# A change to a kernel

A Trainium2 kernel in Tile. Each change is traced through the code before it is run; then its result is given, and at the end why.

## The inputs

From the reference program:

~~~python
D_MODEL = 1024
BATCH = 1
SEQ = 512
DEPTH = 2
N_A_LAYERS = DEPTH // 2
N_B_LAYERS = DEPTH - N_A_LAYERS
CHUNK = 128
A_WIDTH = D_MODEL
A_GROUPS = 8
A_GROUP_DIM = A_WIDTH // A_GROUPS
HEAD_DIM = 64
N_Q_HEADS = D_MODEL // HEAD_DIM
N_KV_HEADS = 4
GQA_GROUP = N_Q_HEADS // N_KV_HEADS
WINDOW = 128
BLOCK = 128
D_FF = 2816
CONV_WIDTH = 3
PLE_DIM = 256
EPS = 1e-6
kernel_name = "yoco_gmlp_swa_sink_hybrid"
_drawn_inputs = setup_inputs
def setup_inputs(seed: int = 0) -> dict:
    key = jax.random.key(seed)
    ks = jax.random.split(key, 26)
    f32 = jnp.float32
    def nrm(k, shape, scale):
        return jax.random.normal(k, shape, f32) * scale
    def gain(k, shape):
        return 1.0 + 0.02 * jax.random.normal(k, shape, f32)
    d = D_MODEL
    return {
        "x": nrm(ks[0], (BATCH, SEQ, d), 1.0),
        "p": nrm(ks[1], (DEPTH, BATCH, SEQ, PLE_DIM), 1.0),
        "norm_mix": gain(ks[2], (DEPTH, d)),
        "norm_ffn": gain(ks[3], (DEPTH, d)),
        "norm_ple": gain(ks[4], (DEPTH, d)),
        "norm_kv": gain(ks[5], (d,)),
        "norm_final": gain(ks[6], (d,)),
        "a_w_in": nrm(ks[7], (N_A_LAYERS, d, 2 * A_WIDTH), d ** -0.5),
        "a_norm_v": gain(ks[8], (N_A_LAYERS, A_WIDTH)),
        "a_w_s": nrm(ks[9], (N_A_LAYERS, A_GROUPS, CHUNK, CHUNK), CHUNK ** -0.5),
        "a_b_s": 1.0 + nrm(ks[10], (N_A_LAYERS, A_GROUPS, CHUNK), 0.02),
        "a_w_out": nrm(ks[11], (N_A_LAYERS, A_WIDTH, d), A_WIDTH ** -0.5),
        "w_kv": nrm(ks[12], (d, 2 * N_KV_HEADS * HEAD_DIM), d ** -0.5),
        "b_w_q": nrm(ks[13], (N_B_LAYERS, d, N_Q_HEADS * HEAD_DIM), d ** -0.5),
        "b_sinks": nrm(ks[14], (N_B_LAYERS, N_Q_HEADS), 0.5),
        "b_w_o": nrm(ks[15], (N_B_LAYERS, N_Q_HEADS * HEAD_DIM, d), (N_Q_HEADS * HEAD_DIM) ** -0.5),
        "f_w_up": nrm(ks[16], (DEPTH, d, 2 * D_FF), d ** -0.5),
        "f_conv_w": nrm(ks[17], (DEPTH, CONV_WIDTH, 2 * D_FF), CONV_WIDTH ** -0.5),
        "f_conv_b": nrm(ks[18], (DEPTH, 2 * D_FF), 0.01),
        "f_w_down": nrm(ks[19], (DEPTH, D_FF, d), D_FF ** -0.5),
        "ple_w_in": nrm(ks[20], (DEPTH, PLE_DIM, d), PLE_DIM ** -0.5),
        "ple_w_gate": nrm(ks[21], (DEPTH, d, d), d ** -0.5),
        "ple_b_gate": nrm(ks[22], (DEPTH, d), 0.01),
    }
def setup_inputs(seed=0):
    import zlib
    import numpy as np
    out = dict(_drawn_inputs(seed))
    spreads = {}
    factors = {'norm_mix': 3.428,
     'norm_ffn': 3.746,
     'norm_ple': 64.0,
     'norm_kv': 8.0,
     'norm_final': 7.486,
     'a_norm_v': 7.98,
     'a_b_s': 5.419,
     'b_sinks': 22.768,
     'f_conv_b': 7.294,
     'ple_b_gate': 64.0}
    for name, (base, spread) in spreads.items():
        noise = np.random.default_rng([zlib.crc32(name.encode()), seed]).standard_normal(out[name].shape)
        drawn = base * np.exp(spread * noise) if base else spread * noise
        out[name] = __import__('jax').numpy.asarray(drawn.astype(out[name].dtype))
    for name, factor in factors.items():
        out[name] = (out[name] * factor).astype(out[name].dtype)
    return out
~~~

## The kernel

This version passes the check below. Lines that stand in the diff are not repeated here, as marked.

~~~python
from contextlib import ExitStack
import concourse.bass as bass
import concourse.tile as tile
from concourse import mybir
from concourse._compat import with_exitstack
from concourse.masks import make_identity
F32 = mybir.dt.float32
F32R = mybir.dt.float32r
AF = mybir.ActivationFunctionType
ALU = mybir.AluOpType
P = 128
D = 1024
S = 512
KD = D // P
NC = S // P
FF = 2816
NJ = FF // P
PARTS = [(0, 8), (8, 15), (15, 22)]
SLOTS = 9
HEADS = 16
HD = 64
GROUPS = 4
# ... lines 23 to 28 stand in the diff
    ("norm_mix", 2 * KD), ("norm_ffn", 2 * KD), ("norm_ple", 2 * KD), ("norm_kv", KD),
    ("norm_final", KD), ("a_norm_v", KD), ("conv_w", 2 * 3 * 2 * NJ), ("conv_b", 2 * 2 * NJ),
    ("ple_b_gate", 2 * KD),
]:
    VEC[_name] = _at
    _at += _n
# ... lines 35 to 40 stand in the diff
    const = ctx.enter_context(tc.tile_pool(name="const", bufs=1))
    hp = ctx.enter_context(tc.tile_pool(name="hp", bufs=1))
    xp = ctx.enter_context(tc.tile_pool(name="xp", bufs=1))
    ap = ctx.enter_context(tc.tile_pool(name="arena", bufs=1))
# ... lines 45 to 58 stand in the diff
    def plan_ffn(l):
        for i, (j0, j1) in enumerate(PARTS):
            if i == 0:
                plan_cols(t["w_up"][l], j1, KD)
            else:
                plan_cols(t["w_up"][l, j0 + 1 : j1], j1 - j0 - 1, KD)
# ... lines 65 to 99 stand in the diff
            src = raws[i][:, lo : lo + n]
            nc.scalar.copy(wh[:, :n], src)
            nc.vector.tensor_sub(wl[:, :n], src, wh[:, :n].bitcast(F32))
            ready[u] = (wh, wl, n)
            state["unit"] += 1
    def take():
        u = state["next"]
# ... lines 107 to 114 stand in the diff
            parts += [(wh, wl, j * cols) for j in range(n // cols)]
        assert len(parts) == kk
        return parts
    def mm3(ps, parts, xs, c0, n=P, first=True, last=True):
        for k, ((wh, wl, off), (xh, xl)) in enumerate(zip(parts, xs)):
            a, b = off + c0, off + c0 + n
            st = first and k == 0
            en = last and k == len(parts) - 1
# ... lines 123 to 170 stand in the diff
    def split(src, hi, lo):
        nc.scalar.copy(hi, src)
        nc.vector.tensor_sub(lo, src, hi.bitcast(F32))
    def xtiles(pool, pre, tags):
        res = []
        for k in range(KD):
            hi = pool.tile([P, S], F32R, tag=f"{tags}h{k}", name=f"{pre}h{k}")
            lo = pool.tile([P, S], F32R, tag=f"{tags}l{k}", name=f"{pre}l{k}")
            res.append((hi, lo))
        return res
    class Norm:
        def __init__(self, name, gains):
# ... lines 183 to 191 stand in the diff
                self.acc = sq
            else:
# ... lines 194 to 199 stand in the diff
            std = tp.tile([P, S], F32, tag="sq", name=f"{self.name}std")
            nc.scalar.activation(std, ps, AF.Sqrt, bias=eps)
            r = tp.tile([P, S], F32, tag="rstd", name=f"{self.name}rstd")
            nc.vector.reciprocal(r, std)
            return r
        def rstd_tok(self):
            ps = psum(f"{self.name}mst")
            for c in range(NC):
                nc.tensor.matmul(ps[:, c : c + 1], self.acc[:, c * P : (c + 1) * P], ones[:, 0:1],
                                 start=True, stop=True)
            std = tp.tile([P, NC], F32, tag="stdt", bufs=1, name=f"{self.name}stdt")
            nc.scalar.activation(std, ps[:, :NC], AF.Sqrt, bias=eps)
# ... lines 212 to 217 stand in the diff
        for c in range(4):
            parts = chunk(256, kk)
            for j in range(2):
                m = 2 * c + j
                ps = psum(f"d{m}")
                mm3(ps, parts, xs, j * P)
                nc.vector.tensor_add(h[m], h[m], ps)
                if norm is not None:
                    norm.take(m)
    def ffn(l, norm, nxt):
        xs = norm.xs[0][0]
        rstds = []
        def up(j):
            parts = chunk(256, KD)
            cs = []
            for s in range(2):
                ps = psum(f"up{j}_{s}")
                mm3(ps, parts, xs, s * P)
                if not rstds:
                    rstds.append(norm.rstd())
                hs = tp.tile([P, S], F32, tag="hs", name=f"hs{j}_{s}")
                nc.vector.tensor_mul(hs, ps, rstds[0])
                col = s * NJ + j
                cw = [v("conv_w", (l * 3 + i) * 2 * NJ + col) for i in range(3)]
                c = tp.tile([P, S], F32, tag=f"c{s}", name=f"c{j}_{s}")
                nc.scalar.activation(c, hs, AF.Identity, bias=v("conv_b", l * 2 * NJ + col), scale=cw[2])
                nc.vector.scalar_tensor_tensor(c[:, 1:], hs[:, : S - 1], cw[1], c[:, 1:], op0=ALU.mult, op1=ALU.add)
                nc.vector.scalar_tensor_tensor(c[:, 2:], hs[:, : S - 2], cw[0], c[:, 2:], op0=ALU.mult, op1=ALU.add)
                cs.append(c)
            a = tp.tile([P, S], F32, tag="sg", name=f"a{j}")
            nc.scalar.activation(a, cs[0], AF.Silu)
            nc.vector.tensor_mul(a, a, cs[1])
            hi = ap.tile([P, S], F32R, tag=f"ah{j % SLOTS}", name=f"ah{j}")
            lo = ap.tile([P, S], F32R, tag=f"al{j % SLOTS}", name=f"al{j}")
            split(a, hi, lo)
            return hi, lo
        act = [up(0)]
        pe = None
        for i, (j0, j1) in enumerate(PARTS):
            act += [up(j) for j in range(j0 + 1, j1)]
            last = j1 == NJ
            if last:
                pe = ple_in(l)
            nact = [] if last else [up(j1)]
            dense_add(act, j1 - j0, nxt if last else None)
            act = nact
        return pe
    def ple_in(l):
        pw = chunk(S, 2)
        px = [(a[:, o : o + S], b[:, o : o + S]) for a, b, o in pw]
        pe = []
        for c in range(2):
            parts = chunk(256, 4)
            for q in range(2):
                pq = mp.tile([P, 2, S], F32, tag=f"m{2 * c + q}", name=f"pe{c}_{q}")
                for j in range(2):
                    ps = psum(f"pin{c}_{q}_{j}")
                    mm3(ps, parts[2 * q : 2 * q + 2], px, j * P)
                    nc.scalar.copy(pq[:, j, :], ps)
                    pe.append(pq[:, j, :])
        return pe
    def ple(l, norm, nxt, pe):
        xs = norm.xs[0][0]
        rstd = None
        for c in range(4):
            parts = chunk(256, KD)
            for j in range(2):
                m = 2 * c + j
                ps = psum(f"gate{m}")
                mm3(ps, parts, xs, j * P)
                if rstd is None:
                    rstd = norm.rstd()
                z = tp.tile([P, S], F32, tag="hs", name=f"z{m}")
                nc.vector.tensor_mul(z, ps, rstd)
                sg = tp.tile([P, S], F32, tag="sg", name=f"gs{m}")
                nc.scalar.activation(sg, z, AF.Sigmoid, bias=v("ple_b_gate", l * KD + m))
                nc.vector.tensor_mul(sg, sg, pe[m])
# ... lines 295 to 316 stand in the diff
    nc.vector.reciprocal(rv, rv)
    for c in range(NC):
        nc.vector.tensor_scalar_mul(zv[c], zv[c], rv[:, c : c + 1])
    us = []
    for c in range(4):
        parts = chunk(256, KD)
        for j in range(2):
            m = 2 * c + j
            ps = psum(f"u{m}")
            mm3(ps, parts, xs, j * P)
            z = tp.tile([P, S], F32, tag="hs", name=f"uz{m}")
            nc.vector.tensor_mul(z, ps, rstd)
            u = tp.tile([P, S], F32, tag="sg", name=f"u{m}")
            nc.scalar.activation(u, z, AF.Gelu_apprx_tanh)
            sp = psum(f"s{m}")
            for b in range(NC):
                nc.tensor.matmul(sp[:, b * P : (b + 1) * P], zv[b][:, m * P : (m + 1) * P], wsT[:, m, :],
                                 start=True, stop=True)
            s = tp.tile([P, S], F32, tag="c0", name=f"s{m}")
            nc.vector.scalar_tensor_tensor(
                s.rearrange("p (b t) -> p b t", b=NC), sp.rearrange("p (b t) -> p b t", b=NC), v("a_norm_v", m),
                bS[:, m : m + 1, :].to_broadcast([P, NC, P]), op0=ALU.mult, op1=ALU.add)
            nc.vector.tensor_mul(u, u, s)
            hi = ap.tile([P, S], F32R, tag=f"ah{m}", name=f"ush{m}")
            lo = ap.tile([P, S], F32R, tag=f"al{m}", name=f"usl{m}")
            split(u, hi, lo)
            us.append((hi, lo))
    nf = Norm("nf0", [(xp, "x", gain("norm_ffn", 0))])
    dense_add(us, KD, nf)
    npl = Norm("np0", [(xp, "x", gain("norm_ple", 0))])
    pe = ffn(0, nf, npl)
# ... lines 348 to 457 stand in the diff
    def rows(w):
        return w.reshape(w.shape[0] // P, P, w.shape[1]).transpose(1, 0, 2)
    def cols(w, n=256):
        r = rows(w)
        return r.reshape(P, r.shape[1], -1, n).transpose(2, 0, 1, 3).reshape(w.shape[1] // n, P, -1)
    def per_feature(x):
        return x.reshape(-1, P).T
    o = {}
    o["xT"] = a["x"][0].T.reshape(KD, P, S)
    o["pT"] = np.stack([rows(a["p"][l, 0].T) for l in range(2)])
    o["vec"] = np.concatenate(
        [per_feature(a[n]) for n in ("norm_mix", "norm_ffn", "norm_ple", "norm_kv", "norm_final", "a_norm_v",
                                     "f_conv_w", "f_conv_b", "ple_b_gate")], axis=1)
    o["wsT"] = a["a_w_s"][0].transpose(2, 0, 1)
    o["b_s"] = a["a_b_s"][0].reshape(-1)
    o["sinks"] = a["b_sinks"][0]
    o["w_u"] = cols(a["a_w_in"][0][:, :D])
    o["w_v"] = cols(a["a_w_in"][0][:, D:])
    o["w_out"] = cols(a["a_w_out"][0])
    up = []
    for l in range(2):
        w = a["f_w_up"][l]
        g, u = (rows(x).reshape(P, KD, NJ, P) for x in (w[:, :FF], w[:, FF:]))
        up.append(np.stack([g, u], axis=3).transpose(2, 0, 1, 3, 4).reshape(NJ, P, -1))
    o["w_up"] = np.stack(up)
    o["w_down"] = np.stack([cols(a["f_w_down"][l]) for l in range(2)])
    o["w_pin"] = np.stack([cols(a["ple_w_in"][l]).reshape(2, 2, P, -1).transpose(0, 2, 1, 3).reshape(2, P, -1)
                           for l in range(2)])
    o["w_gate"] = np.stack([cols(a["ple_w_gate"][l]) for l in range(2)])
    o["w_kv"] = cols(a["w_kv"])
    o["w_q"] = cols(a["b_w_q"][0])
    o["w_o"] = cols(a["b_w_o"][0])
    return {k: np.ascontiguousarray(x) for k, x in o.items()}
def kernel(**inputs):
    import numpy as np
    import concourse.bacc as bacc
    from concourse.bass_utils import run_bass_kernel_spmd
    nc = bacc.Bacc("TRN2", target_bir_lowering=False, num_devices=1)
    arrays, args = {}, {}
    for name, a in _layout(inputs).items():
        arrays[f"in_{name}"] = a
        args[name] = nc.dram_tensor(f"in_{name}", a.shape, mybir.dt.from_np(a.dtype), kind="ExternalInput").ap()
    out = nc.dram_tensor("out_0", (KD, P, S), F32, kind="ExternalOutput").ap()
    with tile.TileContext(nc) as tc:
        tile_yoco(tc, args, out)
    r = run_bass_kernel_spmd(nc, [arrays], core_ids=[0])
    y = np.asarray(r.results[0]["out_0"])
    return np.ascontiguousarray(y.reshape(D, S).T).reshape(1, S, D)
~~~

## The check

Each version is built for the chip and then run in the instruction-level simulator with its race detector on. The run must end, and the outputs must be finite and agree with the reference within bounds. A version can fail by a data race, a semaphore race, a deadlock, NaN or inf, wrong values, a read of memory that it has not written, or a refusal by the build. The simulator fills memory that was never written with NaN and refuses most reads of bytes that still belong to an earlier tile. Tile gives a tile its slot at its first write; tiles of one tag take their slots in the order in which the code first writes them, while other ready work may be reordered; a deadlock over slots is found when the kernel is built.

## Change 1, to the kernel above

~~~diff
--- before.py
+++ after.py
@@ -23,6 +23,7 @@
 GQ = HEADS // GROUPS
 EPS = 1e-6
 FAR = 1e37
+FILL = {2: (1, 0), 3: (1, 1), 5: (2, 0), 7: (2, 1), 9: (3, 0), 11: (3, 1)}
 VEC = {}
 _at = 0
 for _name, _n in [
@@ -35,6 +36,7 @@
 NVEC = _at
 UNIT = 1024
 WBUFS = 4
+FIRST = [(0, 2), (2, 4), (4, 8)]
 @with_exitstack
 def tile_yoco(ctx: ExitStack, tc: tile.TileContext, t, out: bass.AP):
     nc = tc.nc
@@ -45,14 +47,18 @@
     wp = ctx.enter_context(tc.tile_pool(name="wp", bufs=1))
     mp = ctx.enter_context(tc.tile_pool(name="mp", bufs=1))
     tp = ctx.enter_context(tc.tile_pool(name="tp", bufs=2))
-    mmp = ctx.enter_context(tc.tile_pool(name="mmp", bufs=4, space=bass.MemoryType.PSUM))
-    scp = ctx.enter_context(tc.tile_pool(name="scp", bufs=1, space=bass.MemoryType.PSUM))
+    mmp = ctx.enter_context(tc.tile_pool(name="mmp", bufs=8, space=bass.MemoryType.PSUM))
     def psum(name):
         return mmp.tile([P, S], F32, tag="mm", name=name)
     pieces = []
-    def plan(ap_, n, cols, keep=False):
-        m = n if n <= UNIT else (n // cols + 1) // 2 * cols
-        pieces.append((ap_, n, [(0, m), (m, n - m)] if m < n else [(0, n)], keep))
+    def plan(ap_, n, cols, own=None):
+        if own and len(own) > 1:
+            m = n // len(own)
+            cuts = [(q * m, m) for q in range(len(own))]
+        else:
+            m = n if n <= UNIT else (n // cols + 1) // 2 * cols
+            cuts = [(0, m), (m, n - m)] if m < n else [(0, n)]
+        pieces.append((ap_, n, cuts, own))
     def plan_cols(w, n_chunks, kk, cols=256, k0=0):
         for c in range(n_chunks):
             plan(w[c, :, k0 * cols : (k0 + kk) * cols], kk * cols, cols)
@@ -65,35 +71,49 @@
             if i + 1 < len(PARTS):
                 plan_cols(t["w_up"][l, j1 : j1 + 1], 1, KD)
             else:
-                plan(t["pT"][l], 2 * S, S, keep=True)
+                plan(t["pT"][l], 2 * S, S, own=[(mp, "m4", "m5")])
                 plan_cols(t["w_pin"][l], 2, 4)
             plan_cols(t["w_down"][l], 4, j1 - j0, k0=j0)
-    plan_cols(t["w_v"], 4, KD)
+    for k0, k1 in FIRST:
+        plan(t["w_v"][0, :, k0 * 256 : k1 * 256], (k1 - k0) * 256, 256)
+    plan_cols(t["w_v"][1:], 3, KD)
     plan_cols(t["w_u"], 4, KD)
     plan_cols(t["w_out"], 4, KD)
     plan_ffn(0)
     plan_cols(t["w_gate"][0], 4, KD)
-    plan_cols(t["w_kv"], 2, KD)
-    plan_cols(t["w_q"], 4, KD)
+    plan_cols(t["w_kv"][0:1], 1, KD)
+    plan_cols(t["w_q"][0:1], 1, KD)
+    plan_cols(t["w_kv"][1:2], 1, KD)
+    plan_cols(t["w_q"][1:4], 3, KD)
     plan_cols(t["w_o"], 4, KD)
     plan_ffn(1)
-    plan_cols(t["w_gate"][1], 4, KD)
-    units = [(i, lo, n) for i, (_, _, cuts, _) in enumerate(pieces) for lo, n in cuts]
+    plan_cols(t["w_gate"][1], 2, KD)
+    free = [j % SLOTS for j in range(NJ, NJ + 8)]
+    for c in range(2):
+        plan(t["w_gate"][1, 2 + c], 2 * UNIT, 256,
+             own=[(ap, f"ah{q}", f"al{q}") for q in free[4 * c : 4 * c + 4]])
+    units = [(i, q, lo, n) for i, p in enumerate(pieces) for q, (lo, n) in enumerate(p[2])]
     raws, ready = {}, {}
-    state = {"raw": 0, "unit": 0, "next": 0}
+    state = {"raw": 0, "unit": 0, "next": 0, "tags": [0, 1, 2], "turn": 0, "pt": 0}
+    def load(upto):
+        while state["raw"] < min(upto, len(pieces)):
+            j = state["raw"]
+            a, m = pieces[j][:2]
+            tags = state["tags"]
+            r = wp.tile([P, 2 * UNIT], F32, tag=f"r{tags[state['turn'] % len(tags)]}", bufs=1, name=f"wraw{j}")
+            state["turn"] += 1
+            nc.sync.dma_start(r[:, :m], a)
+            raws[j] = r
+            state["raw"] += 1
     def pump(upto):
         while state["unit"] < min(upto, len(units)):
-            i, lo, n = units[state["unit"]]
-            while state["raw"] <= i:
-                j = state["raw"]
-                a, m = pieces[j][:2]
-                r = wp.tile([P, 2 * UNIT], F32, tag="wraw", bufs=3, name=f"wraw{j}")
-                nc.sync.dma_start(r[:, :m], a)
-                raws[j] = r
-                state["raw"] += 1
+            i, q, lo, n = units[state["unit"]]
+            load(i + 1)
             u = state["unit"]
-            if pieces[i][3]:
-                wh, wl = (mp.tile([P, UNIT], F32R, tag=f"m{s}", name=f"keep{u}_{s}") for s in (4, 5))
+            own = pieces[i][3]
+            if own:
+                pool, *tags = own[q]
+                wh, wl = (pool.tile([P, n], F32R, tag=tg, name=f"own{u}_{tg}") for tg in tags)
             else:
                 wh = wp.tile([P, UNIT], F32R, tag="wh", bufs=WBUFS, name=f"wh{u}")
                 wl = wp.tile([P, UNIT], F32R, tag="wl", bufs=WBUFS, name=f"wl{u}")
@@ -107,8 +127,8 @@
         pump(u + 1)
         state["next"] += 1
         return ready.pop(u)
-    def chunk(cols, kk):
-        pump(state["next"] + WBUFS)
+    def chunk(cols, kk, ahead=WBUFS):
+        pump(state["next"] + ahead)
         parts = []
         while len(parts) < kk:
             wh, wl, n = take()
@@ -123,48 +143,29 @@
             nc.tensor.matmul(ps, wh[:, a:b], xh, start=st, stop=False)
             nc.tensor.matmul(ps, wh[:, a:b], xl, start=False, stop=False)
             nc.tensor.matmul(ps, wl[:, a:b], xh, start=False, stop=en)
-    def mm3t(ps, xs, parts, c0, n, tok):
-        last = len(parts) - 1
+    def mm3t(ps, xs, parts, c0, n, tok, first=True, last=True):
         for k, ((wh, wl, off), (xh, xl)) in enumerate(zip(parts, xs)):
             a, b = off + c0, off + c0 + n
             s = slice(tok * P, (tok + 1) * P)
-            nc.tensor.matmul(ps, xh[:, s], wh[:, a:b], start=k == 0, stop=False)
+            st = first and k == 0
+            en = last and k == len(parts) - 1
+            nc.tensor.matmul(ps, xh[:, s], wh[:, a:b], start=st, stop=False)
             nc.tensor.matmul(ps, xl[:, s], wh[:, a:b], start=False, stop=False)
-            nc.tensor.matmul(ps, xh[:, s], wl[:, a:b], start=False, stop=k == last)
+            nc.tensor.matmul(ps, xh[:, s], wl[:, a:b], start=False, stop=en)
     vec = const.tile([P, NVEC], F32, name="vec")
-    nc.scalar.dma_start(vec, t["vec"])
+    nc.sync.dma_start(vec, t["vec"])
     def v(name, i):
         c = VEC[name] + i
         return vec[:, c : c + 1]
-    h = []
-    for k in range(KD):
-        hk = hp.tile([P, S], F32, tag=f"h{k}", name=f"h{k}")
-        nc.sync.dma_start(hk, t["xT"][k])
-        h.append(hk)
-    pump(2)
+    h = [hp.tile([P, S], F32, tag=f"h{k}", name=f"h{k}") for k in range(KD)]
+    for i, (k0, k1) in enumerate(FIRST):
+        load(i + 1)
+        for k in range(k0, k1):
+            nc.sync.dma_start(h[k], t["xT"][k])
     ones = const.tile([P, P], F32, name="ones")
     nc.vector.memset(ones, 1.0 / D)
     eps = const.tile([P, 1], F32, name="eps")
     nc.vector.memset(eps, EPS)
-    ident = const.tile([P, P], F32, name="ident")
-    make_identity(nc, ident)
-    dist = const.tile([P, 2 * P], F32, name="dist")
-    nc.gpsimd.iota(dist, pattern=[[-1, 2 * P]], base=P, channel_multiplier=1,
-                   allow_small_or_imprecise_dtypes=True)
-    nc.gpsimd.affine_select(out=dist, in_=dist, pattern=[[-1, 2 * P]], compare_op=ALU.is_ge,
-                            fill=FAR, base=P, channel_multiplier=1)
-    nc.gpsimd.affine_select(out=dist, in_=dist, pattern=[[1, 2 * P]], compare_op=ALU.is_ge,
-                            fill=FAR, base=-1, channel_multiplier=-1)
-    wsT = mp.tile([P, 8, P], F32, tag="m4", name="wsT")
-    nc.scalar.dma_start(wsT, t["wsT"])
-    bS = mp.tile([P, 8, P], F32, tag="m5", name="bS")
-    nc.scalar.dma_start(bS.rearrange("p a b -> p (a b)"), t["b_s"].partition_broadcast(P))
-    sink = const.tile([P, HEADS], F32, name="sink")
-    nc.scalar.dma_start(sink, t["sinks"].partition_broadcast(P))
-    sink8 = const.tile([P, HEADS], F32, name="sink8")
-    nc.vector.tensor_scalar_mul(sink8, sink, 8.0)
-    nc.gpsimd.affine_select(out=wsT, in_=wsT, pattern=[[0, 8], [1, P]], compare_op=ALU.is_ge,
-                            fill=0.0, base=0, channel_multiplier=-1)
     def split_scaled(src, g, hi, lo):
         nc.scalar.activation(hi, src, AF.Copy, scale=g)
         nc.vector.scalar_tensor_tensor(lo, src, g, hi.bitcast(F32), op0=ALU.mult, op1=ALU.subtract)
@@ -183,9 +184,10 @@
             self.name = name
             self.xs = [(xtiles(pool, f"{name}{i}", tags), g) for i, (pool, tags, g) in enumerate(gains)]
             self.acc = None
-        def take(self, k):
-            for xs, g in self.xs:
-                split_scaled(h[k], g(k), *xs[k])
+        def split(self, k, i):
+            xs, g = self.xs[i]
+            split_scaled(h[k], g(k), *xs[k])
+        def square(self, k):
             sq = tp.tile([P, S], F32, tag="sq", name=f"{self.name}sq{k}")
             nc.scalar.activation(sq, h[k], AF.Square)
             if self.acc is None:
@@ -194,6 +196,9 @@
                 acc = tp.tile([P, S], F32, tag="acc", name=f"{self.name}acc{k}")
                 nc.gpsimd.tensor_add(acc, self.acc, sq)
                 self.acc = acc
+        def take(self, k):
+            self.split(k, 0)
+            self.square(k)
         def rstd(self):
             ps = psum(f"{self.name}ms")
             nc.tensor.matmul(ps, ones, self.acc, start=True, stop=True)
@@ -212,6 +217,8 @@
             r = tp.tile([P, NC], F32, tag="rstdt", bufs=1, name=f"{self.name}rstdt")
             nc.vector.reciprocal(r, std)
             return r
+    def slope(hd):
+        return 2.0 ** (-8.0 * (hd + 1) / HEADS)
     def gain(name, l=0):
         return lambda k: v(name, l * KD + k)
     def dense_add(xs, kk, norm, take_next=True):
@@ -295,22 +302,56 @@
                 nc.vector.tensor_add(h[m], h[m], sg)
                 nxt.take(m)
     n0 = Norm("n0", [(xp, "x", gain("norm_mix", 0))])
+    xs = n0.xs[0][0]
+    vps = [psum(f"v0_{c}") for c in range(NC)]
+    for k0, k1 in FIRST:
+        parts = chunk(256, k1 - k0, ahead=1)
+        for k in range(k0, k1):
+            n0.split(k, 0)
+        for k in range(k0, k1):
+            for c in range(NC):
+                mm3t(vps[c][:, :256], xs[k : k + 1], parts[k - k0 : k - k0 + 1], 0, 256, c, k == 0, k == KD - 1)
     for k in range(KD):
-        n0.take(k)
-    xs = n0.xs[0][0]
+        n0.square(k)
+    ident = const.tile([P, P], F32, name="ident")
+    make_identity(nc, ident)
+    far = const.tile([P, 2 * P], F32, name="far")
+    nc.gpsimd.iota(far, pattern=[[1, 2 * P]], base=-P, channel_multiplier=-1,
+                   allow_small_or_imprecise_dtypes=True)
+    nc.gpsimd.affine_select(out=far, in_=far, pattern=[[-1, 2 * P]], compare_op=ALU.is_ge,
+                            fill=-FAR, base=P, channel_multiplier=1)
+    nc.gpsimd.affine_select(out=far, in_=far, pattern=[[1, 2 * P]], compare_op=ALU.is_ge,
+                            fill=-FAR, base=-1, channel_multiplier=-1)
+    qscale = const.tile([P, KD], F32, name="qscale")
+    for hd in range(HEADS):
+        nc.gpsimd.memset(qscale[hd % 2 * HD : (hd % 2 + 1) * HD, hd // 2 : hd // 2 + 1], 1.0 / (8.0 * slope(hd)))
+    wsT = mp.tile([P, 8, P], F32, tag="m4", name="wsT")
+    nc.scalar.dma_start(wsT, t["wsT"])
+    bS = mp.tile([P, 8, P], F32, tag="m5", name="bS")
+    nc.scalar.dma_start(bS.rearrange("p a b -> p (a b)"), t["b_s"].partition_broadcast(P))
+    sink = const.tile([P, HEADS], F32, name="sink")
+    nc.scalar.dma_start(sink, t["sinks"].partition_broadcast(P))
+    nc.gpsimd.affine_select(out=wsT, in_=wsT, pattern=[[0, 8], [1, P]], compare_op=ALU.is_ge,
+                            fill=0.0, base=0, channel_multiplier=-1)
     rt = n0.rstd_tok()
-    rstd = n0.rstd()
     zv = [mp.tile([P, D], F32, tag=f"m{c}", name=f"zv{c}") for c in range(NC)]
     ssv = const.tile([P, NC, 4], F32, name="ssv")
+    rstd = None
     for q in range(4):
-        parts = chunk(256, KD)
+        if q:
+            parts = chunk(256, KD)
         for c in range(NC):
-            ps = psum(f"v{q}_{c}")
-            mm3t(ps[:, :256], xs, parts, 0, 256, c)
+            if q:
+                ps = psum(f"v{q}_{c}")
+                mm3t(ps[:, :256], xs, parts, 0, 256, c)
+            else:
+                ps = vps[c]
             z = zv[c][:, q * 256 : (q + 1) * 256]
             nc.scalar.activation(z, ps[:, :256], AF.Gelu_apprx_tanh, scale=rt[:, c : c + 1])
             sq = tp.tile([P, S], F32, tag="sq", name=f"vsq{q}_{c}")
             nc.scalar.activation(sq[:, :256], z, AF.Square, accum_out=ssv[:, c, q : q + 1])
+        if q == 0:
+            rstd = n0.rstd()
     rv = const.tile([P, NC], F32, name="rv")
     nc.vector.tensor_reduce(rv, ssv, axis=mybir.AxisListType.X, op=ALU.add)
     nc.scalar.activation(rv, rv, AF.Sqrt, bias=eps, scale=1.0 / D)
@@ -348,110 +389,215 @@
     nm = Norm("n1", [(ap, "a", gain("norm_kv")), (xp, "x", gain("norm_mix", 1))])
     ple(0, npl, nm, pe)
     xkv, xq = nm.xs[0][0], nm.xs[1][0]
-    rt = nm.rstd_tok()
-    rstd = nm.rstd()
-    kds = [mp.tile([P, 2, S], F32, tag=f"m{j}", name=f"kd{j}") for j in range(2)]
-    kd = [kds[g // 2][:, g % 2, :] for g in range(GROUPS)]
+    at = ctx.enter_context(tc.tile_pool(name="at", bufs=1))
+    kh = [mp.tile([P, 2, S], F32R, tag=f"m{j}", name=f"kh{j}") for j in range(2)]
+    kl = [mp.tile([P, 2, S], F32R, tag=f"m{2 + j}", name=f"kl{j}") for j in range(2)]
+    sides = [slice(0, HD), slice(HD, P)]
     parts = chunk(256, KD)
+    kps = []
     for j in range(2):
         ps = psum(f"k{j}")
         mm3(ps, parts, xkv, j * P)
+        kps.append(ps)
+        for k in range(4 * j, 4 * j + 4):
+            nm.split(k, 1)
+    rt = nm.rstd_tok()
+    rstd = nm.rstd()
+    def queries(parts, g, j):
+        ps = psum(f"q{g}_{j}")
+        mm3(ps, parts, xq, j * P)
+        qf = tp.tile([P, S], F32, tag="sq", name=f"qf{g}_{j}")
+        m = 2 * g + j
+        nc.vector.scalar_tensor_tensor(qf, ps, qscale[:, m : m + 1], rstd, op0=ALU.mult, op1=ALU.mult)
+        qs = []
         for e in range(2):
-            lo = slice(e * HD, (e + 1) * HD)
-            for f in range(2):
-                nc.vector.tensor_mul(kd[2 * j + e][f * HD : (f + 1) * HD, :], ps[lo, :], rstd[lo, :])
+            q = tp.tile([P, S], F32R, tag=("hs", "sg", "c0", "c1")[2 * j + e], name=f"q{g}_{j}_{e}")
+            me, it = sides[e], sides[1 - e]
+            nc.scalar.copy(q[me, :], qf[me, :])
+            nc.vector.tensor_sub(q[it, :], qf[me, :], q[me, :].bitcast(F32))
+            qs.append(q)
+        return qs
     parts = chunk(256, KD)
-    vt = mp.tile([P, NC, 256], F32, tag="m2", name="vt")
-    for c in range(NC):
+    state["tags"] = [0, 1]
+    qs = {0: queries(parts, 0, 0)}
+    for j in range(2):
+        kf = tp.tile([P, S], F32, tag="acc", name=f"kf{j}")
+        nc.vector.tensor_mul(kf, kps[j], rstd)
+        for e in range(2):
+            me = sides[e]
+            for side in (me, sides[1 - e]):
+                nc.scalar.copy(kh[j][side, e, :], kf[me, :])
+            for side in sides:
+                nc.vector.tensor_sub(kl[j][side, e, :], kf[me, :], kh[j][me, e, :].bitcast(F32))
+    qs[0] += queries(parts, 0, 1)
+    vt = wp.tile([P, 2, NC, 256], F32R, tag="r2", bufs=1, name="vt")
+    def values(parts, c):
         ps = psum(f"vv{c}")
         mm3t(ps[:, :256], xkv, parts, 0, 256, c)
-        nc.scalar.activation(vt[:, c, :], ps[:, :256], AF.Copy, scale=rt[:, c : c + 1])
-    oh = [ap.tile([P, S], F32R, tag=f"ah{m}", name=f"oh{m}") for m in range(KD)]
-    ol = [ap.tile([P, S], F32R, tag=f"al{m}", name=f"ol{m}") for m in range(KD)]
-    def attend(g, n, qs):
+        nc.scalar.activation(vt[:, 0, c, :], ps[:, :256], AF.Copy, scale=rt[:, c : c + 1])
+        nc.vector.scalar_tensor_tensor(vt[:, 1, c, :], ps[:, :256], rt[:, c : c + 1], vt[:, 0, c, :].bitcast(F32),
+                                       op0=ALU.mult, op1=ALU.subtract)
+    o2 = [[ap.tile([P, S], F32R, tag=f"a{x}{m}", name=f"o{x}{m}") for x in "hl"] for m in range(KD)]
+    steps = [(g, n) for g in range(GROUPS) for n in range(NC)]
+    live = {}
+    def scores(i):
+        g, n = steps[i]
         k0 = 0 if n else P
         nk = 2 * P - k0
         t0 = (n - 1) * P + k0
-        sc = scp.tile([P, GQ, 2 * P], F32, tag="sc", name=f"sc{g}_{n}")
-        pr = mp.tile([P, GQ, 2 * P], F32, tag=f"m{3 + n % 2}", name=f"pr{g}_{n}")
+        pr = mp.tile([P, GQ, 2 * P], F32, tag=f"m{4 + i % 2}", name=f"pr{i}")
+        mx = at.tile([P, GQ], F32, tag="mx", bufs=2, name=f"mx{i}")
         for e in range(GQ):
-            lo = slice((e % 2) * HD, (e % 2 + 1) * HD)
-            nc.tensor.matmul(sc[:, e, :nk], qs[e // 2][lo, n * P : (n + 1) * P], kd[g][lo, t0 : t0 + nk],
-                             start=True, stop=True)
-            slope = 2.0 ** (-8.0 * (GQ * g + e + 1) / HEADS)
-            nc.vector.scalar_tensor_tensor(pr[:, e, :nk], dist[:, k0:], -8.0 * slope, sc[:, e, :nk],
-                                           op0=ALU.mult, op1=ALU.add)
-        mx = tp.tile([P, GQ], F32, tag="mx", name=f"mx{g}_{n}")
-        nc.vector.tensor_reduce(mx, pr[:, :, :nk], axis=mybir.AxisListType.X, op=ALU.max)
-        hs = slice(GQ * g, GQ * (g + 1))
-        nc.vector.tensor_max(mx, mx, sink8[:, hs])
-        nm_ = tp.tile([P, GQ], F32, tag="nm", name=f"nm{g}_{n}")
-        nc.vector.tensor_scalar_mul(nm_, mx, -0.125)
-        sm = tp.tile([P, GQ], F32, tag="sm", name=f"sm{g}_{n}")
+            if e % 2 == 0:
+                sc = psum(f"sc{i}_{e}")
+            o = sc[:, (e % 2) * 256 : (e % 2) * 256 + nk]
+            q = qs[g][e][:, n * P : (n + 1) * P]
+            nc.tensor.matmul(o, q, kh[g // 2][:, g % 2, t0 : t0 + nk], start=True, stop=False)
+            nc.tensor.matmul(o, q, kl[g // 2][:, g % 2, t0 : t0 + nk], start=False, stop=True)
+            hd = GQ * g + e
+            nc.vector.tensor_tensor_reduce(out=pr[:, e, :nk], in0=far[:, k0:], in1=o, scale=slope(hd),
+                                           scalar=sink[:, hd : hd + 1], op0=ALU.add, op1=ALU.max,
+                                           accum_out=mx[:, e : e + 1])
+        neg = at.tile([P, GQ], F32, tag="neg", bufs=2, name=f"neg{i}")
+        nc.vector.tensor_scalar_mul(neg, mx, -1.0)
+        sm = at.tile([P, GQ], F32, tag="sm", bufs=2, name=f"sm{i}")
         for e in range(GQ):
-            nc.scalar.activation(pr[:, e, :nk], pr[:, e, :nk], AF.Exp, bias=nm_[:, e : e + 1], scale=0.125,
+            nc.scalar.activation(pr[:, e, :nk], pr[:, e, :nk], AF.Exp, bias=neg[:, e : e + 1],
                                  accum_out=sm[:, e : e + 1])
-        ds = tp.tile([P, GQ], F32, tag="ds", name=f"ds{g}_{n}")
-        nc.vector.tensor_add(ds, sink[:, hs], nm_)
+        ds = at.tile([P, GQ], F32, tag="ds", bufs=2, name=f"ds{i}")
+        nc.vector.tensor_add(ds, sink[:, GQ * g : GQ * (g + 1)], neg)
         nc.scalar.activation(ds, ds, AF.Exp)
+        live[i] = (pr, nk, sm, ds)
+    def weights(i):
+        pr, nk, sm, ds = live[i]
         nc.vector.tensor_add(ds, ds, sm)
         nc.vector.reciprocal(ds, ds)
+        dg = tp.tile([P, GQ, P], F32, tag="acc", name=f"dg{i}")
         for e in range(GQ):
-            nc.vector.tensor_scalar_mul(pr[:, e, :nk], pr[:, e, :nk], ds[:, e : e + 1])
-        return pr, nk
-    def mix(g, n, pr, nk):
-        nb = nk // P
-        tr = scp.tile([P, 2, S], F32, tag="tr", name=f"tr{g}_{n}")
-        for b in range(nb):
+            nc.gpsimd.tensor_scalar_mul(dg[:, e, :], ident, ds[:, e : e + 1])
+        live[i] = (pr, nk, dg)
+    def turn(i):
+        pr, nk, dg = live[i]
+        pts = []
+        for b in range(nk // P):
+            tr = psum(f"tr{i}_{b}")
             for e in range(GQ):
-                nc.tensor.transpose(tr[:, b, e * P : (e + 1) * P], pr[:, e, b * P : (b + 1) * P], ident)
-        pt = mp.tile([P, 2, S], F32, tag="m5", name=f"pt{g}_{n}")
-        nc.scalar.copy(pt[:, 0, :], tr[:, 0, :])
-        if nb == 2:
-            nc.vector.tensor_copy(pt[:, 1, :], tr[:, 1, :])
-        ps = psum(f"pv{g}_{n}")
-        for b in range(nb):
-            c = n - nb + 1 + b
-            nc.tensor.matmul(ps[:HD, :], vt[:, c, g * HD : (g + 1) * HD], pt[:, b, :], start=b == 0, stop=b == nb - 1)
+                nc.tensor.matmul(tr[:, e * P : (e + 1) * P], pr[:, e, b * P : (b + 1) * P], dg[:, e, :],
+                                 start=True, stop=True)
+            q = state["pt"] = (state["pt"] + 1) % 3
+            pool, tag = (ap, f"{SLOTS - 1}") if q == 2 else (at, f"{q}")
+            ph = pool.tile([P, S], F32R, tag=f"ah{tag}", name=f"ph{i}_{b}")
+            pl = pool.tile([P, S], F32R, tag=f"al{tag}", name=f"pl{i}_{b}")
+            split(tr, ph, pl)
+            pts.append((ph, pl))
+        live[i] = pts
+    def mix(i):
+        g, n = steps[i]
+        pts = live.pop(i)
+        ps = psum(f"pv{i}")
+        for b, (ph, pl) in enumerate(pts):
+            c = n - len(pts) + 1 + b
+            vh, vl = (vt[:, x, c, g * HD : (g + 1) * HD] for x in range(2))
+            end = b == len(pts) - 1
+            nc.tensor.matmul(ps[:HD, :], vh, ph, start=b == 0, stop=False)
+            nc.tensor.matmul(ps[:HD, :], vh, pl, start=False, stop=False)
+            nc.tensor.matmul(ps[:HD, :], vl, ph, start=False, stop=end)
         cols = slice(n * P, (n + 1) * P)
         for e in range(GQ):
-            m, lo = 2 * g + e // 2, slice((e % 2) * HD, (e % 2 + 1) * HD)
+            oh, ol = o2[2 * g + e // 2]
             src = ps[:HD, e * P : (e + 1) * P]
-            nc.scalar.copy(oh[m][lo, cols], src)
-            nc.vector.tensor_sub(ol[m][lo, cols], src, oh[m][lo, cols].bitcast(F32))
-    def queries(parts, g, j):
-        ps = psum(f"q{g}_{j}")
-        mm3(ps, parts, xq, j * P)
-        q = tp.tile([P, S], F32, tag=f"c{j}", name=f"q{g}_{j}")
-        nc.vector.tensor_mul(q, ps, rstd)
-        return q
-    pend = []
-    parts = chunk(256, KD)
-    qs = [queries(parts, 0, j) for j in range(2)]
-    for g in range(GROUPS):
-        nq = []
-        for n in range(NC):
-            a = attend(g, n, qs)
-            if g + 1 < GROUPS and n % 2 == 0:
-                if n == 0:
-                    parts = chunk(256, KD)
-                nq.append(queries(parts, g + 1, n // 2))
-            if pend:
-                mix(*pend.pop())
-            pend.append((g, n, *a))
-        qs = nq
-    mix(*pend.pop())
+            nc.scalar.copy(oh[sides[e % 2], cols], src)
+            nc.vector.tensor_sub(ol[sides[e % 2], cols], src, oh[sides[e % 2], cols].bitcast(F32))
+    box = {}
+    def fill(i):
+        if i < 2:
+            if i == 0:
+                box["v"] = chunk(256, KD)
+            for c in (2 * i, 2 * i + 1):
+                values(box["v"], c)
+        elif i in FILL:
+            g, j = FILL[i]
+            if j == 0:
+                box["q"] = chunk(256, KD)
+                qs[g] = []
+            qs[g] += queries(box["q"], g, j)
+        elif i in (13, 14, 15):
+            m = i - 13
+            if m % 2 == 0:
+                box[m // 2] = chunk(256, KD)
+            ps = psum(f"o{m}")
+            mm3(ps, box[m // 2][:6], o2[:6], m % 2 * P, last=False)
+            box[f"o{m}"] = ps
+    last = len(steps)
+    for i in range(last + 2):
+        if i < last:
+            scores(i)
+            fill(i)
+        if 0 <= i - 2:
+            mix(i - 2)
+        if 0 <= i - 1 < last:
+            turn(i - 1)
+        if i < last:
+            weights(i)
+    state["tags"] = [0, 1, 2]
     nf = Norm("nf1", [(xp, "x", gain("norm_ffn", 1))])
-    dense_add(list(zip(oh, ol)), KD, nf)
+    for c in range(4):
+        parts = box[c] if c in box else chunk(256, KD)
+        for m in (2 * c, 2 * c + 1):
+            ps = box.get(f"o{m}")
+            if ps is None:
+                ps = psum(f"o{m}")
+                mm3(ps, parts, o2, m % 2 * P)
+            else:
+                mm3(ps, parts[6:], o2[6:], m % 2 * P, first=False)
+            nc.vector.tensor_add(h[m], h[m], ps)
+            nf.take(m)
     npl = Norm("np1", [(xp, "x", gain("norm_ple", 1))])
     pe = ffn(1, nf, npl)
-    fin = Norm("fin", [])
-    ple(1, npl, fin, pe)
-    rstd = fin.rstd()
-    for k in range(KD):
-        y = tp.tile([P, S], F32, tag="hs", name=f"y{k}")
-        nc.vector.scalar_tensor_tensor(y, h[k], v("norm_final", k), rstd, op0=ALU.mult, op1=ALU.mult)
-        (nc.sync if k % 2 else nc.scalar).dma_start(out[k], y)
+    xs = npl.xs[0][0]
+    parts, rstd = [], None
+    N = S // 2
+    for hf in range(2):
+        cols = slice(hf * N, (hf + 1) * N)
+        xc = [(a[:, cols], b[:, cols]) for a, b in xs]
+        ms, acc = None, None
+        for m in range(KD):
+            if hf == 0 and m % 2 == 0:
+                parts.append(chunk(256, KD))
+            ps = psum(f"gate{hf}_{m}")[:, :N]
+            mm3(ps, parts[m // 2], xc, m % 2 * P)
+            if rstd is None:
+                rstd = npl.rstd()
+            z = tp.tile([P, N], F32, tag="hs", name=f"z{hf}_{m}")
+            nc.vector.tensor_mul(z, ps, rstd[:, cols])
+            sg = tp.tile([P, N], F32, tag="sg", name=f"gs{hf}_{m}")
+            nc.scalar.activation(sg, z, AF.Sigmoid, bias=v("ple_b_gate", KD + m))
+            nc.vector.tensor_mul(sg, sg, pe[m][:, cols])
+            nc.vector.tensor_add(h[m][:, cols], h[m][:, cols], sg)
+            sq = tp.tile([P, N], F32, tag="sq", name=f"fsq{hf}_{m}")
+            nc.scalar.activation(sq, h[m][:, cols], AF.Square)
+            if m == 0 or m == KD - 1:
+                nacc = sq
+            else:
+                nacc = tp.tile([P, N], F32, tag="acc", name=f"facc{hf}_{m}")
+                nc.gpsimd.tensor_add(nacc, acc, sq)
+            if m == KD - 1:
+                ms = psum(f"fms{hf}")[:, :N]
+                nc.tensor.matmul(ms, ones, acc, start=True, stop=False)
+                nc.tensor.matmul(ms, ones, nacc, start=False, stop=True)
+            acc = nacc
+        std = tp.tile([P, N], F32, tag="c0", name=f"fstd{hf}")
+        nc.scalar.activation(std, ms, AF.Sqrt, bias=eps)
+        fr = tp.tile([P, N], F32, tag="c1", name=f"frstd{hf}")
+        nc.vector.reciprocal(fr, std)
+        for c in range(4):
+            y = wp.tile([P, 2, N], F32, tag="r0" if c % 2 else "r1", bufs=1, name=f"y{hf}_{c}")
+            for j in range(2):
+                m = 2 * c + j
+                nc.vector.scalar_tensor_tensor(y[:, j, :], h[m][:, cols], v("norm_final", m), fr,
+                                               op0=ALU.mult, op1=ALU.mult)
+            (nc.sync if c % 2 else nc.scalar).dma_start(
+                out[2 * c : 2 * c + 2, :, cols].rearrange("k p s -> p k s"), y)
 def _layout(inputs):
     import numpy as np
     a = {k: np.asarray(x) for k, x in inputs.items()}
~~~

### Trace

1. Hunks, in the diff's order:
 - `FILL` and `FIRST`: two tables, one for steps that emit queries and one for splits of the first weight chunk.
 - Pools: `mmp` goes to 8 PSUM bufs and `scp` is removed.
 - `plan`: `keep` becomes `own`, a list of private tags. The pT unit owns m4/m5; the last two gate chunks own ah/al tags. w_kv and w_q are interleaved.
 - `load`/`pump`: raw tiles rotate over tags r0, r1, r2 instead of one 3-buf tag.
 - `mm3t` gains `first`/`last`. The h loads are interleaved with weight loads, and the constants move later.
 - `Norm`: `take` is divided into `split` and `square`.
 - First v chunk: accumulated over k in four banks.
 - Attention: split K (m0 to m3), split V (r2), per-head query tiles, `tensor_tensor_reduce`, a diagonal matmul in place of transposes, `o2` on ah0..7/al0..7, and a pipeline of `scores`, `fill`, `mix`, `turn`, `weights`.
 - Output projection: partly moved into steps 13 to 15.
 - Final gate stage: done in two column halves, with y in r0/r1.

2. PSUM budget. One tag with 8 bufs of [128,512] F32 is 8 banks of 2 KiB, all of PSUM; `scp` is gone. Start: four `vps` banks plus `rstd_tok` and `rstd`, 6 at most. Late attention: o0, o1, o2 stay live; iteration 15 also allocates two `sc`, one `pv` and two `tr`. The `sc` tiles are free after the reduce, so older tiles drain without needing newer ones.

3. Shared bank in `scores`. Heads e=0 and e=1 use columns 0 and 256 of one bank. By the Trainium skill's PSUM page, `start=True` clears written-bits over the whole bank but not data. Group e=0 has had both matmuls issued before e=1 starts, so nothing is still accumulating. The four `vps` groups interleave, but each has its own bank.

4. Score arithmetic. `far` is iota -128 - p + i, the negated old `dist`, with fill -1e37. `qscale` is 1/(8·slope) for head 2m+e on half e of column m. Then (far + q'·k)·slope = qk/8 - slope·dist, matching the old 0.125 scaling. The reduce starts from `sink`, replacing the old max with `sink8`. Its operands are one SBUF tensor, one PSUM tensor and a [P,1] scalar, within the limit of one PSUM tensor input.

5. Query and key halves. `q[me]` holds the rounded head and `q[it]` its remainder. `kh[j][side, e, :]` holds group 2j+e on both halves, and `kl` likewise. One 128-row contraction with `kh` gives (hi+lo)·kh, and the second adds the `kl` term. All 128 rows of all three tiles are written.

6. Does r2 held by `vt` block a raw load? Every attention chunk is two units, and `pump(next+4)` leaves whole pieces converted. At `state["tags"] = [0, 1]`, q0 and kv1 have been issued for conversion; later loads avoid r2 until the last mix. The tag list then returns to three, so a later r2 load waits only on earlier reads.

7. Weight slots with `box`. At i=15 the chunk pumps w_o chunk 2, whose second unit needs a slot still held by `box[0]`, whose last reader is `mm3(ps, parts[6:], o2[6:], ...)` later in code. That reader needs `mix(15)` but not the pumped unit, so ready work can pass the waiting conversion. No cycle.

8. SBUF bytes: hp 16384, xp 32768, ap 36864, wp 24576 + 32768, mp 24576, tp seven 2 KiB tags twice 28672: 196608. New `at` tiles ah0, ah1, al0, al1: 8192, plus four small tags twice, 256. Constants about 4032, `stdt`/`rstdt` 64. Total 209152 against about 212,800. It fits on the printed tags.

9. Probability path. `turn` computes prᵀ·diag(ds), the normalised transpose. `ph`/`pl` rotate over at 0, at 1 and ap 8, which `o2` does not use. `pr(i)` reuses the slot of `pr(i-2)`, last read in `turn(i-2)` at iteration i-1. Ordered correctly.

10. Who writes `o2` before the early output projection reads it? The loop body is `scores(i)`, `fill(i)`, then `mix(i - 2)`, then `turn(i - 1)`, then `weights(i)`. Step i is group i//4 and chunk i%4. `mix` writes `oh[sides[e % 2], cols]` with `cols = slice(n * P, (n + 1) * P)` for m = 2g + e//2.
 First trips: mix(0) at i=2 writes o2[0] and o2[1], columns 0:128.
 Middle trip: mix(8) at i=10 first writes o2[4] and o2[5], columns 0:128; mix(9) at 11; mix(10) at 12 writes 256:384.
 Trip i=13: `scores(13)`, then `fill(13)` with m=0 runs `mm3(ps, box[m // 2][:6], o2[:6], m % 2 * P, last=False)`. `mm3` passes `xh` and `xl` whole, all 512 columns.
 At that point o2[4] and o2[5] lack columns 384:512, which belong to step 11 (g=2, n=3). `mix(11)` is the next call of the same iteration, after `fill(13)`.

11. Can scheduling repair that order? The dependency is taken from code order, so the matmul is a reader preceding `mix(11)`'s write, and the write must wait for it. The bytes under tags ah4/al4 and ah5/al5 last held the key-value norm tiles (`Norm("n1", [(ap, "a", ...`), an earlier tile. The new tile never wrote its last quarter before the read. This follows to a failure on every schedule.

12. Steps 14 and 15 come after `mix(11)`, so o1 and o2 would read full tiles; only o0 is affected. The finishing matmuls use `parts[6:]` with `o2[6:]` after `mix(15)`, which is correct.

13. Tail. The last FFN part uses slots 6, 7, 8, 0, 1, 2, 3; private gate tiles take 4 to 8 and 0 to 2 with width 512, pumped after the down projection reads. The final sum splits KD squares as `acc` plus the last `sq`, both accumulated in one bank. Nothing fails there.

14. Weighing. The certain fault is `fill(13)` reading columns 384:512 of o2[4] and o2[5] one call before `mix(11)` writes them. No race comes first, because the read and later write are ordered, only the wrong way round. A remaining doubt is acceptance of `tensor_tensor_reduce` by the builder, which the Trainium skill does not settle. The forecast is a refused read of bytes not yet written by their tile.

Verdict before the run: it reads memory that it has not written, or goes out of bounds (chance of passing: 4 in 100).

### Result

The version read memory that it had not written, or went out of bounds.

~~~text
RuntimeError: Attempt to read data for sbuf tensor oh4_4575 (id: 710) accessed memory that's potentially conflicting with
  - n10h4_4008 (line 178, id: 598)
~~~

## Trying a fix

Step 10 found it. `oh4_4575` (id 710) is o2[4]'s high tile, read whole by `fill(13)`; its unwritten last quarter still belongs to `n10h4_4008` (line 178, id 598), the norm tile under tag ah4. Calling `mix(11)` before `fill(13)` cures o2[4] and o2[5].

~~~diff
--- before.py
+++ after.py
@@ -533,7 +533,8 @@
         if i < last:
             scores(i)
-            fill(i)
         if 0 <= i - 2:
             mix(i - 2)
+        if i < last:
+            fill(i)
         if 0 <= i - 1 < last:
             turn(i - 1)
~~~

At i=13, steps 0 to 11 are now mixed, so all 512 columns of o2[0] to o2[5] precede their read. Values are filled by i=1, before `mix(0)` at i=2, and queries still precede their scores. No tile is added; o0 to o2 hold three of eight PSUM slots, leaving five. The changed PSUM order and the still unseen output projection, final gate and numerical results are the remaining risks. Chance of passing: 85 in 100.

The patched version passed the check.

The run confirms that `mix(i - 2)` before `fill(i)` closes the refused read and that no second fault showed in the check; the patched version was not run on a chip. The patch cures the fault and keeps the early projections at steps 13 to 15. It gives up the place of `fill` ahead of `mix` in every step, though only step 13 needed the new order. Starting the projections at step 14 would be another place to mend.

## Why change 1 failed

The deciding rule is the check's own: most reads of bytes that still belong to an earlier tile are refused, here the matmul's read of its operand tile among them. A tile filled block by block must therefore have every block written, in code order, before a reader takes it whole. In the kernel before the change, `dense_add(list(zip(oh, ol)), KD, nf)` came after the last `mix`.

A chip would be harmed too (not run): by the code's order the matmul multiplies leftover norm values into o0 for the last 128 tokens, and the write in `mix(11)` comes too late.

The trace in hindsight. Steps 10 and 11 decided it, and the run of the patched version bears them out. Recounted: the 209152-byte sum against about 212,800, the slots 6, 7, 8, 0, 1, 2, 3, and `mix(8)` at i=10 all hold. Step 4 took from unprinted semantics that `tensor_tensor_reduce` scales after the add, and step 7 relied on the scheduler passing a waiting conversion. The patched version keeps the code of both, so its build and its values settle them for the checker, and also the doubt in step 14 about builder acceptance. The trace named no second fault, and the run showed none.

To carry over. When a consumer of tiles filled block by block is moved into a software-pipelined loop, find the iteration and call position that write the last block of each tile it reads whole, and check that the consumer comes after it in code order.
